# A change to a kernel

A Trainium2 kernel in Tile. Each change is traced through the code before it is run; then its result is given, and at the end why.

## The inputs

From the reference program:

~~~python
D_MODEL = 1024
BATCH = 1
SEQ = 512
DEPTH = 2
GRID_W = 64
CTX_LEN = 256
N_MIXERS = 2
BLOCK = 128
WINDOW = 128
HEAD_DIM = 64
A_HEADS = D_MODEL // HEAD_DIM
A_KV_HEADS = max(1, A_HEADS // 8)
B_HEADS = D_MODEL // (2 * HEAD_DIM)
D_FF = 4 * D_MODEL
N_MOD = 6
ROPE_BASE = 10000.0
LN_EPS = 1e-5
SUBLN_EPS = 1e-5
NEG_INF = -1e30
DEEPNORM_ALPHA = (2 * DEPTH) ** 0.25
DEEPNORM_BETA = (8 * DEPTH) ** -0.25
N_A_LAYERS = (DEPTH + 1) // 2
N_B_LAYERS = DEPTH // 2
kernel_name = 'hybrid_swa_sink_diffattn_dit_block'
_drawn_inputs = setup_inputs
def setup_inputs(seed: int = 0) -> dict:
    key = jax.random.key(seed)
    ks = jax.random.split(key, 32)
    D = D_MODEL
    f32 = jnp.float32
    def nrm(k, shape, fan_in, gain=1.0):
        return jax.random.normal(k, shape, f32) * (gain * fan_in ** -0.5)
    def small(k, shape, s):
        return jax.random.normal(k, shape, f32) * s
    return {
        'x': jax.random.normal(ks[0], (BATCH, SEQ, D), f32),
        'c': jax.random.normal(ks[1], (BATCH, D), f32),
        'ctx': jax.random.normal(ks[2], (BATCH, CTX_LEN, D), f32),
        'c_ctx': jax.random.normal(ks[3], (D,), f32),
        'w_ada': nrm(ks[4], (DEPTH, D, N_MOD * D), D, 0.5),
        'b_ada': small(ks[5], (DEPTH, N_MOD * D), 0.02),
        'ln1_g': 1.0 + small(ks[6], (DEPTH, D), 0.05),
        'ln1_b': small(ks[7], (DEPTH, D), 0.02),
        'ln2_g': 1.0 + small(ks[8], (DEPTH, D), 0.05),
        'ln2_b': small(ks[9], (DEPTH, D), 0.02),
        'a_wq': nrm(ks[10], (N_A_LAYERS, D, A_HEADS * HEAD_DIM), D),
        'a_wk': nrm(ks[11], (N_A_LAYERS, D, A_KV_HEADS * HEAD_DIM), D),
        'a_wv': nrm(ks[12], (N_A_LAYERS, D, A_KV_HEADS * HEAD_DIM), D),
        'a_wo': nrm(ks[13], (N_A_LAYERS, A_HEADS * HEAD_DIM, D), A_HEADS * HEAD_DIM, DEEPNORM_BETA),
        'a_sink': small(ks[14], (N_A_LAYERS, A_HEADS), 1.0),
        'b_wq': nrm(ks[15], (N_B_LAYERS, D, B_HEADS * 2 * HEAD_DIM), D),
        'b_wk': nrm(ks[16], (N_B_LAYERS, D, B_HEADS * 2 * HEAD_DIM), D),
        'b_wv': nrm(ks[17], (N_B_LAYERS, D, B_HEADS * 2 * HEAD_DIM), D),
        'b_wo': nrm(ks[18], (N_B_LAYERS, B_HEADS * 2 * HEAD_DIM, D), B_HEADS * 2 * HEAD_DIM, DEEPNORM_BETA),
        'b_lq1': small(ks[19], (N_B_LAYERS, HEAD_DIM), 0.1),
        'b_lk1': small(ks[20], (N_B_LAYERS, HEAD_DIM), 0.1),
        'b_lq2': small(ks[21], (N_B_LAYERS, HEAD_DIM), 0.1),
        'b_lk2': small(ks[22], (N_B_LAYERS, HEAD_DIM), 0.1),
        'b_subln_g': 1.0 + small(ks[23], (N_B_LAYERS, 2 * HEAD_DIM), 0.05),
        'mlp_w1': nrm(ks[24], (DEPTH, D, D_FF), D),
        'mlp_w2': nrm(ks[25], (DEPTH, D_FF, D), D_FF, DEEPNORM_BETA),
    }
def setup_inputs(seed=0):
    import zlib
    import numpy as np
    out = dict(_drawn_inputs(seed))
    spreads = {}
    factors = {'ctx': 2.971,
     'b_ada': 3.228,
     'a_wq': 5.559,
     'a_wk': 5.555,
     'a_sink': 8.0,
     'b_lq1': 8.0,
     'b_lk1': 8.0,
     'b_lq2': 8.0,
     'b_lk2': 8.0,
     'b_subln_g': 8.0}
    for name, (base, spread) in spreads.items():
        noise = np.random.default_rng([zlib.crc32(name.encode()), seed]).standard_normal(out[name].shape)
        drawn = base * np.exp(spread * noise) if base else spread * noise
        out[name] = __import__('jax').numpy.asarray(drawn.astype(out[name].dtype))
    for name, factor in factors.items():
        out[name] = (out[name] * factor).astype(out[name].dtype)
    return out
~~~

## The kernel

This version passes the check below. Parts that the changes do not touch are left out, as marked.

~~~python
import math
from contextlib import ExitStack
import numpy as np
import concourse.bacc as bacc
import concourse.bass as bass
import concourse.tile as tile
from concourse import mybir
from concourse._compat import with_exitstack
from concourse.bass_utils import run_bass_kernel_spmd
F32 = mybir.dt.float32
F32R = mybir.dt.float32r
AF = mybir.ActivationFunctionType
ALU = mybir.AluOpType
AX = mybir.AxisListType
P = 128
D = 1024
KT = D // P
SEQ = 512
CTX = 256
TOK = SEQ + CTX
NTB = TOK // P
NXB = SEQ // P
HD = 64
A_HEADS = 16
# ... lines 25 to 27 left out
DEPTH = 2
# ... lines 29 to 32 left out
class Flow:
    def __init__(self):
        self.T = 0.0
# ... lines 36 to 38 left out
    def pe(self, us):
        self.T += us
    def use(self, eng, us, after=None):
        s = max(self.busy[eng], self.T if after is None else after)
        self.busy[eng] = s + us
        return s + us + 0.1
    def add(self, gen, prio, ready=0.0):
        self.n += 1
        self.jobs.append([prio, self.n, gen, ready])
    def run(self, filler=None):
        while self.jobs:
            best, soon = None, None
            for j in self.jobs:
                r = j[3]() if callable(j[3]) else j[3]
                if r <= self.T:
                    if best is None or (j[0], j[1]) < (best[0], best[1]):
                        best = j
                elif soon is None or r < soon:
                    soon = r
            if best is None:
                if filler is not None and soon > self.T + 0.5 and next(filler, None) is not None:
                    self.pe(0.87)
                    continue
                assert soon < 1e17, "no job can go on"
                self.T = soon
                continue
            r = next(best[2], None)
            if r is None:
                self.jobs.remove(best)
            else:
                best[3] = r
class Slots:
    def __init__(self, n):
        self.free = [0.0] * n
    def when(self):
        return min(self.free)
    def take(self, until=1e18):
        i = self.free.index(min(self.free))
        self.free[i] = until
        return i
    def give(self, i, t):
        self.free[i] = t
# ... lines 81 to 86 left out
def mm(n):
    return max(n / 2400 + 0.003, 0.108)
NEVER = 1e18
@with_exitstack
def hybrid_block(ctx: ExitStack, tc: tile.TileContext, t: dict, out: bass.AP, dbg=None):
# ... lines 92 to 94 left out
    const = ctx.enter_context(tc.tile_pool(name="const", bufs=1))
    dram = ctx.enter_context(tc.tile_pool(name="dram", bufs=1, space=bass.MemoryType.DRAM))
    wpool = ctx.enter_context(tc.tile_pool(name="wpool", bufs=1))
    bpool = ctx.enter_context(tc.tile_pool(name="bpool", bufs=4))
    small = ctx.enter_context(tc.tile_pool(name="small", bufs=4))
    ps = ctx.enter_context(tc.tile_pool(name="ps", bufs=1, space=PSUM))
    fl = Flow()
    mS = Slots(2)
    mm_ = Slots(4)
    def psS(name):
        return ps.tile([P, 1024], F32, name=name, tag="S", bufs=2)
    def psm(name):
        return ps.tile([P, 512], F32, name=name, tag="m", bufs=4)
    def f(x):
        return x.bitcast(F32)
    def load_const(name, shape, pool=None):
# ... lines 111 to 118 stand in the diff
        l = wpool.tile([P, 1024], F32R, name="w_l", tag="wl", bufs=5)
        nc.vector.tensor_tensor(out=l[:, :n], in0=raw[:, :n], in1=f(h)[:, :n], op=ALU.subtract)
        return h, l
    def mm3(o, lh, ll, rh, rl, start, stop):
        nc.tensor.matmul(out=o, lhsT=lh, rhs=rh, start=start, stop=False)
        nc.tensor.matmul(out=o, lhsT=lh, rhs=rl, start=False, stop=False)
        nc.tensor.matmul(out=o, lhsT=ll, rhs=rh, start=False, stop=stop)
    cT = load_const("cT", [P, KT, 2])
# ... lines 127 to 129 left out
    sig = const.tile([P, KT, 2], F32, name="sig")
    nc.scalar.activation(out=sig, in_=cT, func=AF.Exp, scale=-1.0)
    nc.vector.tensor_scalar(out=sig, in0=sig, scalar1=1.0, scalar2=None, op0=ALU.add)
    nc.vector.reciprocal(out=sig, in_=sig)
    nc.vector.tensor_tensor(out=sig, in0=sig, in1=cT, op=ALU.mult)
    cs = const.tile([P, KT, 2, 2], F32R, name="cs")
    nc.scalar.copy(out=cs[:, :, :, 0], in_=sig)
    nc.vector.tensor_tensor(out=cs[:, :, :, 1], in0=sig, in1=f(cs)[:, :, :, 0], op=ALU.subtract)
    mods = [const.tile([P, 6, KT, 2], F32, name=f"mods{l}") for l in range(DEPTH)]
# ... lines 139 to 149 stand in the diff
                nc.tensor.matmul(out=pr[0:4, :], lhsT=st, rhs=h[:, kk * 512:(kk + 1) * 512],
                                 start=(k == 0), stop=False)
                nc.tensor.matmul(out=pr[0:4, :], lhsT=st, rhs=lo[:, kk * 512:(kk + 1) * 512],
                                 start=False, stop=(k == KT - 1))
            if u < 3:
                yield 1
        rows = adap[0].tile([4, 512], F32, name="ada_rows", tag="ada_rows", bufs=1)
        nc.scalar.copy(out=rows, in_=pr[0:4, :])
        mm_.give(slot, fl.T + 1)
        yield 1
        pt = psm("ada_t")
        mm_.take(fl.T + 1)
        for j in range(4):
            nc.tensor.transpose(out=pt[:, 4 * j:4 * j + 4], in_=rows[:, j * P:(j + 1) * P], identity=ident[0:4, 0:4])
        red = small.tile([P, 4, 2], F32, name="ada_red", tag="ada_red", bufs=2)
        nc.vector.tensor_reduce(out=red, in_=pt[:, 0:16].rearrange("p (k s b) -> p k s b", k=4, s=2),
                                axis=AX.X, op=ALU.add)
        ks = slice(half * 4, half * 4 + 4)
        dst = mods[l][:, m, ks, :]
        nc.vector.tensor_tensor(out=dst, in0=red,
                                in1=badaT[:, l, m, ks].unsqueeze(2).broadcast_to([P, 4, 2]), op=ALU.add)
        if m in (1, 4):
            nc.vector.tensor_scalar(out=dst, in0=dst, scalar1=1.0, scalar2=None, op0=ALU.add)
        if m in (2, 5) and half == 1:
            yield 1
            pg = psm("gate_t")
            mm_.take(fl.T + 1)
            nc.tensor.transpose(out=pg[0:16, 0:P], in_=mods[l][:, m].rearrange("p k s -> p (k s)"), identity=ident)
            gs = adap[0].tile([16, P], F32, name="gate_s", tag="ada_rows", bufs=1)
            nc.scalar.copy(out=gs, in_=pg[0:16, 0:P])
            gd = dram.tile([2, KT, P], F32, name=f"gate_d{l}{m}")
            nc.sync.dma_start(out=gd.rearrange("s k p -> k s p"), in_=gs)
# ... lines 182 to 197 stand in the diff
        g_ = lnT[:, l, ln_g].unsqueeze(2).broadcast_to([P, KT, 2])
        b_ = lnT[:, l, ln_b].unsqueeze(2).broadcast_to([P, KT, 2])
        nc.vector.tensor_tensor(out=A, in0=mods[ml][:, m_sc], in1=g_, op=ALU.mult)
        nc.vector.tensor_tensor(out=B, in0=mods[ml][:, m_sc], in1=b_, op=ALU.mult)
        nc.vector.tensor_tensor(out=B, in0=B, in1=mods[ml][:, m_sh], op=ALU.add)
        return A, B
    def rope(pool, src, tb, G, tag, bufs):
        n = G * HD
        cb = cosT[:, tb:tb + 1, :].broadcast_to([P, G, HD])
        t1 = pool.tile([P, n], F32, name="rope1", tag=tag, bufs=bufs)
        t1 = t1.rearrange("p (g d) -> p g d", d=HD)
        t2 = pool.tile([P, n], F32, name="rope2", tag=tag, bufs=bufs)
        t2 = t2.rearrange("p (g d) -> p g d", d=HD)
        nc.vector.tensor_tensor(out=t1, in0=src, in1=cb, op=ALU.mult)
        nc.vector.tensor_tensor(out=t2[:, :, 0:32], in0=src[:, :, 32:64],
                                in1=sinT[:, tb:tb + 1, 0:32].broadcast_to([P, G, 32]), op=ALU.mult)
        nc.vector.tensor_tensor(out=t2[:, :, 32:64], in0=src[:, :, 0:32],
                                in1=sinT[:, tb:tb + 1, 32:64].broadcast_to([P, G, 32]), op=ALU.mult)
        nc.gpsimd.tensor_tensor(out=t1, in0=t1, in1=t2, op=ALU.add)
        fl.use("D", dve(n))
        fl.use("D", dve(n // 2))
        e = fl.use("D", dve(n // 2))
        return t1, e, fl.use("G", pool2(n), e)
    def bcast_load(pool, src, nm):
        b = pool.tile([P, D], F32, name=nm, tag="bc", bufs=4)
        nc.sync.dma_start(out=b, in_=src.broadcast_to([P, D]))
        return b
# ... lines 225 to 236 left out
    def to_feature_major(pool, xn, tb, hx, A, B, ready):
        s = 0 if tb < NXB else 1
        tok = slice(tb * P, (tb + 1) * P)
        for q in range(2):
            yield mm_.when
            pt = psm("xn_t")
# ... lines 243 to 257 left out
        ready[tb] = fl.T + 2.6
# ... lines 259 to 263 left out
    def hx_tiles(pool, nm, tok=TOK):
        tag = "A" if pool is not bpool else "B"
        return [pool.tile([P, 2, 2, tok], F32R, name=nm, tag=tag, bufs=4) for _ in range(4)]
    def hxs(hx, k, hl, sl):
        return hx[k // 2][:, k % 2, hl, sl]
# ... lines 269 to 274 left out
    def tok_product(pool, src, wsrc, ntb, acc, gates, done):
        for half in range(2):
            W = [wsplit(wsrc(half, u)) for u in range(4)]
            for tb in range(ntb):
                tok = slice(tb * P, (tb + 1) * P)
                yield mm_.when
                pt = psm("y_ps")
                for k in range(KT):
                    h, lo = W[k // 2]
                    c_ = slice((k % 2) * 512, (k % 2) * 512 + 512)
# ... lines 285 to 292 left out
    def scale_inplace(ap, s):
        nc.vector.tensor_scalar(out=ap, in0=ap, scalar1=s, scalar2=None, op0=ALU.mult)
    def mlp(l, hx, ready, apool, pool, ntok, acc, gates, done, extra=None):
        ntb = ntok // P
        parts = [slice(0, 512)] + ([slice(512, ntok)] if ntok > 512 else [])
        for ch in range(4):
            hid = [apool.tile([P, 2, 2, ntok], F32R, name="hid", tag="A", bufs=4) for _ in range(4)]
            state = {}
            def part(ft, i):
                sl = parts[i]
                if i == 0:
                    state[ft] = (wsplit(t["w1"][l, ch * 8 + ft]), psS("h_ps"))
                (h, lo), pt = state[ft]
                for k in range(KT):
                    c_ = slice(k * P, (k + 1) * P)
                    mm3(pt[:, sl], h[:, c_], lo[:, c_], hxs(hx, k, 0, sl), hxs(hx, k, 1, sl), k == 0, k == KT - 1)
                fl.pe(24 * mm(sl.stop - sl.start))
                if i == len(parts) - 1:
                    hd, fi = hid[ft // 2], ft % 2
                    r = pool.tile([P, D], F32, name="relu", tag="xr", bufs=2)
                    nc.scalar.activation(out=r[:, :ntok], in_=pt[:, :ntok], func=AF.Relu)
                    nc.gpsimd.tensor_tensor(out=r[:, :ntok], in0=r[:, :ntok], in1=r[:, :ntok], op=ALU.mult)
                    nc.scalar.copy(out=hd[:, fi, 0], in_=r[:, :ntok])
                    nc.vector.tensor_tensor(out=hd[:, fi, 1], in0=r[:, :ntok], in1=f(hd)[:, fi, 0], op=ALU.subtract)
            if len(parts) == 1:
                order = [(ft, 0) for ft in range(8)]
            else:
                order = [(0, 0), (1, 0), (0, 1), (1, 1)] + [(ft, i) for ft in range(2, 8) for i in range(2)]
            for ft, i in order:
                if ch == 0:
# ... lines 323 to 352 stand in the diff
        nsink = const.tile([P, A_HEADS], F32, name="nsink")
        nc.sync.dma_start(out=nsink, in_=t["a_sink"].broadcast_to([P, A_HEADS]))
        scale_inplace(nsink, -1.0)
        mask = pool.tile([P, 6, P], F32, name="mask", tag="mask")
# ... lines 357 to 363 stand in the diff
        nc.scalar.copy(out=vv[:, 24 * P:], in_=zer[:, 0])
        def vblk(kb, kvh, hl, odd):
            o = ((kb * 2 + kvh) * 2 + hl) * P
            return vv[:, o:o + P] if odd else vv[:, o + HD:o + HD + P]
        def vdst(kb, hl):
            o = kb * 4 * P
            return vv[:, o:o + 4 * P].rearrange("p (k h x) -> p k h x", k=2, h=2)[:, :, hl, HD:P]
# ... lines 371 to 377 stand in the diff
            nc.scalar.copy(out=vdst(tb, 0), in_=vv_)
            nc.vector.tensor_tensor(out=vdst(tb, 1), in0=vv_, in1=f(vdst(tb, 0)), op=ALU.subtract)
# ... lines 380 to 396 stand in the diff
            for g in range(2):
                for hl in range(2):
                    nc.tensor.transpose(out=pk[:, (g * 2 + hl) * P:(g * 2 + hl + 1) * P],
                                        in_=f(stg)[:, hl, g], identity=ident)
            fl.pe(0.43)
            nc.scalar.copy(out=kT[:, :, :, tok], in_=pk[:, 0:512].rearrange("p (g h t) -> p g h t", g=2, h=2))
            e = fl.use("A", act(512))
            mS.take(e)
            kready[tb] = e
        def q_post(half, tb, pt, slot):
            q_ = pt.rearrange("p (g d) -> p g d", d=HD)
            if tb < NXB:
                qr, e, r = rope(pool, q_, tb, 8, "e", EB)
# ... lines 410 to 416 stand in the diff
            r = fl.use("D", dve(512), fl.use("A", act(512), r))
            if tb >= NXB:
                mm_.give(slot, r)
            yield r
            yield mS.when
            pq = psS("qT_ps")
            for j in range(8):
                nc.tensor.transpose(out=pq[:, j * P:(j + 1) * P], in_=f(stg)[:, j], identity=ident)
            fl.pe(0.86)
            for qd in range(2):
                nc.scalar.activation(out=qT[half * 2 + qd][:, tb],
                                     in_=pq[:, qd * 512:(qd + 1) * 512].rearrange("p (h t) -> p h t", h=4),
                                     func=AF.Copy, scale=-SCALE)
                e = fl.use("A", act(512))
# ... lines 431 to 450 stand in the diff
                    tok = slice(tb * P, (tb + 1) * P)
                    yield mm_.when
                    pt = psm("q_ps")
                    for k in range(KT):
                        h, lo = W[k // 2]
                        c_ = slice((k % 2) * 512, (k % 2) * 512 + 512)
# ... lines 457 to 469 stand in the diff
            nl = len(lat) * P
            W_ = nl + CTX
            tok = slice(tb * P, (tb + 1) * P)
            kvh = qd // 2
            yield lambda: (max([qready[(kvh, tb)]] + [kready[b] for b in kbs])
                           if len(qready) == 2 * NTB and st0["done"] >= n - 1 else NEVER)
            es, esl = [], []
            ready = 0
            for j in range(4):
# ... lines 479 to 484 stand in the diff
                        nc.tensor.matmul(out=sp[:, 512 - nl:512], lhsT=qT[qd][:, tb, j],
                                         rhs=kT[:, kvh, hl, lat[0] * P:lat[0] * P + nl],
                                         start=(hl == 0), stop=(hl == 1))
                        fl.pe(mm(nl))
                for hl in range(2):
# ... lines 490 to 496 stand in the diff
                    eo = eo.rearrange("p (a b k) -> p a b k", a=2, b=2)
                    si = si.rearrange("p (a b k) -> p a b k", a=2, b=2)
                else:
                    mk = mask.rearrange("p a b -> p (a b)")[:, 5 * P - W_:5 * P]
# ... lines 501 to 518 stand in the diff
            po = psm("o_ps")
            oslot = mm_.take()
            pend = None
            def av(i, kb, pt_):
                for odd in range(2):
                    c_ = slice(odd * 256, odd * 256 + 256)
                    mm3(po[:, 0:256], vblk(kb, kvh, 0, odd), vblk(kb, kvh, 1, odd), pt_[:, 0, c_], pt_[:, 1, c_],
                        i == 0 and odd == 0, i == len(kbs) - 1 and odd == 1)
                fl.pe(6 * mm(256))
            for i, kb in enumerate(kbs):
                yield lambda: max(mm_.when(), xS.when())
                pp = psm("pT_ps")
# ... lines 531 to 537 stand in the diff
                mm_.take(r)
                xi = xS.take()
                if i == len(kbs) - 1:
                    for q_ in esl:
                        eS.give(q_, fl.T)
                if pend is not None:
                    yield pend[3]
                    av(*pend[:3])
                    xS.give(pend[4], fl.T)
                pend = (i, kb, pt_, r, xi)
                yield 0
            yield pend[3]
            av(*pend[:3])
            xS.give(pend[4], fl.T)
            st0["done"] += 1
            po_ = po[:, 0:256].rearrange("p (a q) -> p a q", a=2)
            nc.scalar.copy(out=oT[qd][:, :, 0, tok], in_=po_)
            nc.vector.tensor_tensor(out=oT[qd][:, :, 1, tok], in0=po_, in1=f(oT[qd])[:, :, 0, tok], op=ALU.subtract)
# ... lines 556 to 565 stand in the diff
        acc = [pool.tile([P, D], F32, name="acc0", tag="acc", bufs=NTB) for _ in range(NTB)]
        for tb in range(NTB):
            nc.sync.dma_start(out=acc[tb], in_=t["xtok"][tb])
            scale_inplace(acc[tb], ALPHA)
        gx = bcast_load(pool, gate_d[(0, 2)][0:1], "g1x")
        gc = bcast_load(pool, gate_d[(0, 2)][1:2], "g1c")
        lg = bcast_load(pool, lnrow[0, 0:1], "l1g")
        lb = bcast_load(pool, lnrow[0, 1:2], "l1b")
        scale_inplace(lg, ALPHA)
        scale_inplace(lb, ALPHA)
        A, B = affine(0, 0, 1, 0, 3, 4, "m0")
        hx = hx_tiles(bpool, "hx0m")
        ready = [NEVER] * NTB
        def done1(tb):
            fl.add(ln_job(pool, acc[tb], tb, hx, A, B, ready, lambda xn, a, b: residual(xn, a, lg, lb)), 0)
        def main0():
            yield from tok_product(pool, oT, lambda half, u: t["a_wo"][half, u], NTB, acc, (gx, gc), done1)
# ... lines 583 to 591 stand in the diff
                st2["A"], st2["B"] = affine(0, 2, 3, 1, 0, 1, "a1")
                st2["hx"] = hx_tiles(bpool, "hx1")
                st2["g"] = bcast_load(pool, lnrow[0, 2:3], "l2g")
                st2["b"] = bcast_load(pool, lnrow[0, 3:4], "l2b")
                scale_inplace(st2["g"], ALPHA)
                scale_inplace(st2["b"], ALPHA)
# ... lines 598 to 601 left out
            fl.add(ln_job(pool, acc[tb], tb, st2["hx"], st2["A"], st2["B"], ready2, res), 0)
        st2 = {}
        ready2 = [NEVER] * NTB
        fl.add(main0(), 2)
        fl.run()
        need((1, 2), (1, 3), (1, 4), (1, 5))
    l0.close()
    hx = st2["hx"]
    apool = ctx.enter_context(tc.tile_pool(name="apool1", bufs=4, reuse_waits="tile"))
    oT = hx_tiles(apool, "oT1", SEQ)
    selT = load_const("selT", [P, 4, 4])
    id4 = const.tile([4, 4], F32R, name="id4")
    nc.scalar.copy(out=id4, in_=ident[0:4, 0:4])
    sublg = load_const("sublnT", [P, 1])
    scale_inplace(sublg, 1.0 - LAM_INIT)
    with tc.tile_pool(name="attn1", bufs=1, reuse_waits="tile") as pool:
        EB1 = 5
        lamv = pool.tile([P, 4, HD], F32, name="lamv", tag="e", bufs=EB1)
        nc.sync.dma_start(out=lamv.rearrange("p a d -> p (a d)"), in_=t["lamv"].broadcast_to([P, 4 * HD]))
# ... lines 621 to 628 left out
        raws = []
# ... lines 630 to 633 left out
        def post1(hd_, tb, pt, slot, R):
            tok = slice(tb * P, (tb + 1) * P)
# ... lines 636 to 661 left out
            pk = psm("kT_ps")
# ... lines 663 to 682 left out
        def proj1():
            for hd_ in range(B_HEADS):
                yield lambda: 0 if st["att"] >= hd_ - 2 else NEVER
                W = [wsplit(t["b_w"][hd_, u], 768) for u in range(4)]
# ... lines 687 to 693 left out
                for tb in range(NTB):
                    tok = slice(tb * P, (tb + 1) * P)
                    c0 = 0 if tb < NXB else P
                    yield lambda: max(mm_.when(), ready2[tb])
                    pt = psm("qkv_ps")
                    slot = mm_.take()
                    for k in range(KT):
                        h, lo = W[k // 2]
                        c_ = slice((k % 2) * 384 + c0, (k % 2) * 384 + 384)
# ... lines 703 to 709 left out
                fl.add(att1(hd_, R), 0)
        def att1(hd_, R):
            kH, kL, qTt, vt = R["kH"], R["kL"], R["qT"], R["vt"]
            yield lambda: max(R["ready"])
            es, ers = [], []
            S = {"av": None}
            def scores(qb):
                em = []
                for tt in range(2):
                    yield lambda: max(mS.when(), eS1.when())
                    ei = eS1.take()
                    sp = psS("s_ps")
                    lq = qTt[:, tt, qb * P:(qb + 1) * P]
                    hs = slice(tt * HD, tt * HD + HD)
                    for c0, c1 in ((0, 512), (512, TOK)):
                        nc.tensor.matmul(out=sp[:, c0:c1], lhsT=lq, rhs=kH[:, tt, c0:c1], start=True, stop=False)
                        nc.tensor.matmul(out=sp[:, c0:c1], lhsT=lq[hs], rhs=kL[hs, c0:c1], start=False, stop=True)
                        fl.pe(2 * mm(c1 - c0))
                    nm = small.tile([P, 1], F32, name="nm", tag="nm")
                    nc.vector.tensor_reduce(out=nm, in_=sp[:, 0:TOK], axis=AX.X, op=ALU.min)
                    e = pool.tile([P, TOK], F32, name="e1", tag="e", bufs=EB1)
                    sm = small.tile([P, 1], F32, name="sm", tag="sm")
                    nc.scalar.activation(out=e, in_=sp[:, 0:TOK], func=AF.Exp, scale=-1.0, bias=nm, accum_out=sm)
                    rc = small.tile([P, 1], F32, name="rc", tag="rc")
                    nc.vector.reciprocal(out=rc, in_=sm)
                    em.append((e, rc, ei))
                    r = fl.use("A", act(TOK) + 0.2, fl.use("D", dve(TOK)))
                    mS.take(r)
# ... lines 738 to 744 stand in the diff
                r = fl.use("D", dve(TOK) + 0.1, r)
                es.append((e0, i0))
                eS1.give(i1, r)
                ers.append(r)
            def av(kp, qp, pt_):
                for a in range(2):
                    kb = kp * 2 + a
                    c_ = slice(a * 256, a * 256 + 256)
                    mm3(po[:, qp * 256:(qp + 1) * 256], vt[:, kb, 0], vt[:, kb, 1], pt_[:, 0, c_], pt_[:, 1, c_],
                        kb == 0, kb == 5)
                fl.pe(6 * mm(256))
            def tr(qp):
                pend = None
                for kp in range(3):
                    yield lambda: max(mm_.when(), xS1.when())
                    pp = psm("pT_ps")
# ... lines 761 to 767 left out
                    pt_ = pool.tile([P, 2, 512], F32R, name="pT", tag="x4", bufs=2)
                    nc.scalar.copy(out=pt_[:, 0], in_=pp)
                    nc.vector.tensor_tensor(out=pt_[:, 1], in0=pp, in1=f(pt_)[:, 0], op=ALU.subtract)
                    r = fl.use("D", dve(512), fl.use("A", act(512)))
                    mm_.take(r)
                    xi = xS1.take()
# ... lines 774 to 847 left out
            for g in range(NG):
# ... lines 849 to 859 left out
                mm_.take(fl.use("D", dve(512)))
                o_ = oT[hh // 2]
                nc.scalar.copy(out=o_[:, hh % 2, 0], in_=orw)
                nc.vector.tensor_tensor(out=o_[:, hh % 2, 1], in0=orw, in1=f(o_)[:, hh % 2, 0], op=ALU.subtract)
                yield 0
        fl.add(proj1(), 2)
        fl.run()
    with tc.tile_pool(name="mlp1", bufs=1, reuse_waits="tile") as pool:
        acc = [pool.tile([P, D], F32, name="acc1", tag="acc", bufs=NXB) for _ in range(NXB)]
        for tb in range(NXB):
            nc.sync.dma_start(out=acc[tb], in_=x_spill[tb])
        gx = bcast_load(pool, gate_d[(1, 2)][0:1], "g1x")
        lg = bcast_load(pool, lnrow[1, 0:1], "l1g")
        lb = bcast_load(pool, lnrow[1, 1:2], "l1b")
        scale_inplace(lg, ALPHA)
        scale_inplace(lb, ALPHA)
        A, B = affine(1, 0, 1, 1, 3, 4, "m1")
        hx = hx_tiles(bpool, "hx1m", SEQ)
        ready = [NEVER] * NXB
        def done3(tb):
            fl.add(ln_job(pool, acc[tb], tb, hx, A, B, ready, lambda xn, a, b: residual(xn, a, lg, lb)), 0)
        def done4(tb):
            if tb == 0:
                st2["g"] = bcast_load(pool, lnrow[1, 2:3], "l2g")
                st2["b"] = bcast_load(pool, lnrow[1, 3:4], "l2b")
            xn = normalise(pool, acc[tb])
            residual(xn, acc[tb], st2["g"], st2["b"])
            nc.sync.dma_start(out=out[tb * P:(tb + 1) * P], in_=acc[tb])
        def main1():
# ... lines 889 to 897 stand in the diff
    rows = SEQ // GRID_W
    row = np.repeat(np.arange(rows, dtype=np.float32), GRID_W)
    col = np.tile(np.arange(GRID_W, dtype=np.float32), rows)
    nf = HD // 4
    inv = (np.float32(ROPE_BASE) ** (-np.arange(nf, dtype=np.float32) / np.float32(nf))).astype(np.float32)
    ang = np.concatenate([row[:, None] * inv, col[:, None] * inv], axis=-1)
    c, s = np.cos(ang).astype(np.float32), np.sin(ang).astype(np.float32)
    def lay(a):
        return np.ascontiguousarray(a.reshape(NXB, P, HD).transpose(1, 0, 2))
    return lay(np.concatenate([c, c], -1)), lay(np.concatenate([-s, s], -1))
def _layout(i):
# ... lines 909 to 912 left out
    r["xtok"] = C(xx.reshape(NTB, P, D))
    r["xT"] = C(xx.T.reshape(KT, P, TOK).transpose(1, 0, 2))
    r["cT"] = C(np.stack([a["c"][0], a["c_ctx"]], -1).reshape(KT, P, 2).transpose(1, 0, 2))
    r["w_ada"] = C(a["w_ada"].reshape(2, 4, 2, P, 6, 2, 512).transpose(0, 4, 5, 1, 3, 2, 6).reshape(2, 6, 2, 4, P, 1024))
    r["badaT"] = C(a["b_ada"].reshape(2, 6, KT, P).transpose(3, 0, 1, 2))
    ln = np.stack([a["ln1_g"], a["ln1_b"], a["ln2_g"], a["ln2_b"]], 1)
    r["lnrow"] = C(ln)
    r["lnT"] = C(ln.reshape(2, 4, KT, P).transpose(3, 0, 1, 2))
    r["a_wkv"] = C(np.concatenate([a["a_wk"][0], a["a_wv"][0]], -1).reshape(2, 4, P, 256).transpose(0, 2, 1, 3)
                   .reshape(2, P, 1024))
    def half(w):
        return C(w.reshape(4, 2, P, 2, 512).transpose(3, 0, 2, 1, 4).reshape(2, 4, P, 1024))
    r["a_wq"] = half(a["a_wq"][0])
# ... lines 926 to 956 left out
~~~

## The check

Each version is built for the chip and then run in the instruction-level simulator with its race detector on. The run must end, and the outputs must be finite and agree with the reference within bounds. A version can fail by a data race, a semaphore race, a deadlock, NaN or inf, wrong values, a read of memory that it has not written, or a refusal by the build. The simulator fills memory that was never written with NaN and refuses most reads of bytes that still belong to an earlier tile. Tile gives a tile its slot at its first write; tiles of one tag take their slots in the order in which the code first writes them, while other ready work may be reordered; a deadlock over slots is found when the kernel is built.

## Change 1, to the kernel above

~~~diff
--- before.py
+++ after.py
@@ -111,8 +111,9 @@
         tl = (pool or const).tile(shape, F32, name="c_" + name, tag="c_" + name)
         nc.sync.dma_start(out=tl, in_=t[name])
         return tl
-    def wsplit(src, n=1024):
-        raw = wpool.tile([P, 1024], F32, name="w_raw", tag="raw", bufs=2)
+    def wsplit(src, n=1024, raw=None):
+        if raw is None:
+            raw = wpool.tile([P, 1024], F32, name="w_raw", tag="raw", bufs=2)
         nc.sync.dma_start(out=raw[:, :n], in_=src)
         h = wpool.tile([P, 1024], F32R, name="w_h", tag="wh", bufs=5)
         nc.scalar.copy(out=h[:, :n], in_=raw[:, :n])
@@ -139,11 +140,11 @@
     gate_d = {}
     ada_done = set()
     adap = []
-    def ada_half(l, m, half):
+    def ada_half(l, m, half, raws=None):
         pr = psm("ada_ps")
         slot = mm_.take()
         for u in range(4):
-            h, lo = wsplit(t["w_ada"][l, m, half, u])
+            h, lo = wsplit(t["w_ada"][l, m, half, u], raw=next(raws) if raws else None)
             for kk in range(2):
                 k = 2 * u + kk
                 st = cs[:, k].rearrange("p a b -> p (a b)")
@@ -182,16 +183,19 @@
             gate_d[(l, m)] = gd.rearrange("s k p -> s (k p)")
         if half == 1:
             ada_done.add((l, m))
-    def ada_stream(lms):
+    def ada_stream(lms, raws=None):
         for l, m in lms:
             for half in range(2):
-                yield from ada_half(l, m, half)
+                yield from ada_half(l, m, half, raws)
     def run_all(g):
         while next(g, None) is not None:
             fl.pe(0.87)
     def need(*lms):
         while not all(x in ada_done for x in lms):
             assert next(filler, None) is not None or all(x in ada_done for x in lms)
+    def filler24():
+        while not {(0, 2), (0, 3), (0, 4)} <= ada_done:
+            yield next(filler)
     def affine(l, ln_g, ln_b, ml, m_sh, m_sc, nm):
         A = const.tile([P, KT, 2], F32, name=f"A{nm}")
         B = const.tile([P, KT, 2], F32, name=f"B{nm}")
@@ -323,30 +327,43 @@
                     yield lambda: max(ready[b] for b in range(parts[i].start // P, parts[i].stop // P))
                 part(ft, i)
                 if extra is not None and i == 0:
-                    next(extra, None)
+                    for _ in range(3):
+                        next(extra, None)
                 yield 0
+            if ch == 0:
+                gates = gates()
             yield from tok_product(pool, hid, lambda half, u: t["w2"][l, ch, half, u], ntb, acc, gates,
                                    done if ch == 3 else (lambda tb: None))
     l0 = ExitStack()
     apool = l0.enter_context(tc.tile_pool(name="apool0", bufs=4, reuse_waits="tile"))
     adap.append(l0.enter_context(tc.tile_pool(name="adap", bufs=1)))
     badaT = load_const("badaT", [P, DEPTH, 6, KT], adap[0])
-    run_all(ada_stream([(0, 1), (0, 0)]))
+    raw6 = [bpool.tile([P, 3, 1024], F32, name="raw6", tag="B", bufs=4) for _ in range(2)]
+    run_all(ada_stream([(0, 1), (0, 0)], iter([raw6[i // 3 % 2][:, i % 3] for i in range(16)])))
     filler = ada_stream([(0, m) for m in (2, 4, 3, 5)] + [(1, m) for m in (1, 0, 2, 4, 3, 5)])
     hx = hx_tiles(apool, "hx0")
     with tc.tile_pool(name="attn0", bufs=1, reuse_waits="tile") as pool:
-        EB, ES = 7, 644
+        EB, ES = 5, 644
+        xraw = [bpool.tile([P, 4, TOK], F32, name="xraw", tag="B", bufs=4) for _ in range(2)]
         for k in range(KT):
-            raw = [pool.tile([P, 512], F32, name="xraw", tag="e", bufs=EB) for _ in range(2)]
-            for s, sl in ((0, slice(0, SEQ)), (1, slice(SEQ, TOK))):
-                n = sl.stop - sl.start
-                rw = raw[s][:, 0:n]
-                nc.sync.dma_start(out=rw, in_=t["xT"][:, k, sl])
-                nc.vector.tensor_scalar(out=rw, in0=rw, scalar1=mods[0][:, 1, k, s:s + 1],
-                                        scalar2=mods[0][:, 0, k, s:s + 1], op0=ALU.mult, op1=ALU.add)
-                nc.scalar.copy(out=hx[k // 2][:, k % 2, 0, sl], in_=rw)
-                nc.vector.tensor_tensor(out=hx[k // 2][:, k % 2, 1, sl], in0=rw,
-                                        in1=f(hx[k // 2])[:, k % 2, 0, sl], op=ALU.subtract)
+            nc.sync.dma_start(out=xraw[k // 4][:, k % 4], in_=t["xT"][:, k])
+        Wkv = [wsplit(t["a_wkv"][u]) for u in range(2)]
+        for k in range(KT):
+            hk = hx[k // 2][:, k % 2]
+            xk = xraw[k // 4][:, k % 4]
+            sc, sh = mods[0][:, 1, k], mods[0][:, 0, k]
+            nc.scalar.activation(out=hk[:, 0, 0:SEQ], in_=xk[:, 0:SEQ], func=AF.Identity, scale=sc[:, 0:1],
+                                 bias=sh[:, 0:1])
+            nc.vector.tensor_scalar(out=xk[:, 0:SEQ], in0=xk[:, 0:SEQ], scalar1=sc[:, 0:1], scalar2=sh[:, 0:1],
+                                    op0=ALU.mult, op1=ALU.add)
+            nc.vector.tensor_tensor(out=hk[:, 1, 0:SEQ], in0=xk[:, 0:SEQ], in1=f(hk)[:, 0, 0:SEQ], op=ALU.subtract)
+            nc.gpsimd.tensor_tensor(out=xk[:, SEQ:TOK], in0=xk[:, SEQ:TOK], in1=sc[:, 1:2].broadcast_to([P, CTX]),
+                                    op=ALU.mult)
+            nc.gpsimd.tensor_tensor(out=xk[:, SEQ:TOK], in0=xk[:, SEQ:TOK], in1=sh[:, 1:2].broadcast_to([P, CTX]),
+                                    op=ALU.add)
+            nc.scalar.copy(out=hk[:, 0, SEQ:TOK], in_=xk[:, SEQ:TOK])
+            nc.gpsimd.tensor_tensor(out=hk[:, 1, SEQ:TOK], in0=xk[:, SEQ:TOK], in1=f(hk)[:, 0, SEQ:TOK],
+                                    op=ALU.subtract)
         cosT = load_const("cosT", [P, NXB, HD])
         sinT = load_const("sinT", [P, NXB, HD])
         lnT = load_const("lnT", [P, DEPTH, 4, KT])
@@ -357,7 +374,7 @@
         nc.sync.dma_start(out=mask, in_=t["mask"])
         kT = pool.tile([P, 2, 2, TOK], F32R, name="kT0", tag="kT0")
         vv = pool.tile([P, 24 * P + HD], F32R, name="v0", tag="v0")
-        zer = pool.tile([P, 1, HD], F32, name="zer", tag="x4", bufs=2)
+        zer = pool.tile([P, 1, HD], F32, name="zer", tag="x4", bufs=3)
         nc.vector.memset(zer, 0.0)
         nc.scalar.copy(out=vv[:, 0:24 * P].rearrange("p (b x) -> p b x", x=P)[:, :, 0:HD],
                        in_=zer.broadcast_to([P, 24, HD]))
@@ -371,7 +388,7 @@
         qT = [bpool.tile([P, NTB, 4, P], F32R, name="qT0", tag="B", bufs=4) for _ in range(4)]
         kready = {}
         qready = {}
-        def kv_post(tb, pt, slot):
+        def kv_post(tb, pt, slot, sl):
             tok = slice(tb * P, (tb + 1) * P)
             kk_ = pt[:, 0:P].rearrange("p (g d) -> p g d", d=HD)
             vv_ = pt[:, P:2 * P].rearrange("p (g d) -> p g d", d=HD)
@@ -380,17 +397,17 @@
             e = fl.use("D", dve(128), fl.use("A", act(128)))
             if tb < NXB:
                 kr, e, r = rope(pool, kk_, tb, 2, "e", EB)
-                mm_.give(slot, e)
+                sl.give(slot, e)
             else:
                 kr, r = kk_, e
-            stg = pool.tile([P, 1024], F32R, name="kstg", tag="x4", bufs=2)
+            stg = pool.tile([P, 1024], F32R, name="kstg", tag="x4", bufs=3)
             stg = stg[:, 0:512].rearrange("p (h g u d) -> p h g u d", h=2, g=2, u=2)
             krb = kr.unsqueeze(2).broadcast_to([P, 2, 2, HD])
             nc.scalar.copy(out=stg[:, 0], in_=krb)
             nc.vector.tensor_tensor(out=stg[:, 1], in0=krb, in1=f(stg)[:, 0], op=ALU.subtract)
             r = fl.use("D", dve(256), fl.use("A", act(256), r))
             if tb >= NXB:
-                mm_.give(slot, r)
+                sl.give(slot, r)
             yield r
             yield mS.when
             pk = psS("kT_ps")
@@ -410,7 +427,7 @@
                 mm_.give(slot, e)
             else:
                 qr, r = q_, fl.T
-            stg = pool.tile([P, 1024], F32R, name="qstg", tag="x4", bufs=2)
+            stg = pool.tile([P, 1024], F32R, name="qstg", tag="x4", bufs=3)
             stg = stg.rearrange("p (g u d) -> p g u d", g=8, u=2)
             nc.scalar.copy(out=stg[:, :, 0], in_=qr)
             nc.vector.tensor_tensor(out=stg[:, :, 1], in0=qr, in1=f(stg)[:, :, 0], op=ALU.subtract)
@@ -431,20 +448,19 @@
             mS.take(e)
             qready[(half, tb)] = e
         def proj():
-            W = [wsplit(t["a_wkv"][u]) for u in range(2)]
+            pts = [psm("kv_ps") for _ in range(4)] + [psS("kv_ps") for _ in range(2)]
+            slots = [mm_.take() for _ in range(4)] + [mS.take() for _ in range(2)]
+            for k in range(KT):
+                h, lo = Wkv[k // 4]
+                c_ = slice((k % 4) * 256, (k % 4) * 256 + 256)
+                for tb in range(NTB):
+                    tok = slice(tb * P, (tb + 1) * P)
+                    mm3(pts[tb][:, 0:256], hxs(hx, k, 0, tok), hxs(hx, k, 1, tok), h[:, c_], lo[:, c_],
+                        k == 0, k == KT - 1)
+                fl.pe(18 * mm(256))
             for tb in range(NTB):
-                tok = slice(tb * P, (tb + 1) * P)
-                yield mm_.when
-                pt = psm("kv_ps")
-                for k in range(KT):
-                    h, lo = W[k // 4]
-                    c_ = slice((k % 4) * 256, (k % 4) * 256 + 256)
-                    mm3(pt[:, 0:256], hxs(hx, k, 0, tok), hxs(hx, k, 1, tok), h[:, c_], lo[:, c_],
-                        k == 0, k == KT - 1)
-                fl.pe(24 * mm(256))
-                fl.add(kv_post(tb, pt, mm_.take()), 1)
-                next(filler, None)
-                yield 0
+                fl.add(kv_post(tb, pts[tb], slots[tb], mm_ if tb < 4 else mS), 1)
+            yield 0
             for half in range(2):
                 W = [wsplit(t["a_wq"][half, u]) for u in range(4)]
                 for tb in range(NTB):
@@ -457,13 +473,20 @@
                         mm3(pt, hxs(hx, k, 0, tok), hxs(hx, k, 1, tok), h[:, c_], lo[:, c_], k == 0, k == KT - 1)
                     fl.pe(24 * mm(512))
                     fl.add(q_post(half, tb, pt, mm_.take()), 1)
-                    for _ in range(3):
-                        next(filler, None)
-                        fl.pe(0.87)
                     yield 0
         oT = hx_tiles(apool, "oT0")
-        eS = Slots(EB)
-        xS = Slots(2)
+        EX = 4
+        eS = Slots(EB + EX)
+        xS = Slots(3)
+        ebig = {}
+        def etile(i, qd):
+            if i < EB:
+                return pool.tile([P, ES], F32, name="e0", tag="e", bufs=EB)
+            key = min(qd, 1)
+            if key not in ebig:
+                p_, tag = (apool, "A") if key == 0 else (bpool, "B")
+                ebig[key] = p_.tile([P, EX, ES], F32, name="ebig", tag=tag, bufs=4)
+            return ebig[key][:, i - EB]
         def group(n, tb, qd):
             lat = [kb for kb in (tb - 1, tb, tb + 1) if 0 <= kb < NXB] if tb < NXB else []
             kbs = lat + [4, 5]
@@ -479,6 +502,7 @@
                 yield lambda: max(mS.when(), eS.when())
                 hd_ = qd * 4 + j
                 esl.append(eS.take())
+                e = etile(esl[-1], qd)
                 sp = psS("s_ps")
                 for hl in range(2):
                     if nl:
@@ -490,7 +514,6 @@
                     nc.tensor.matmul(out=sp[:, 512:512 + CTX], lhsT=qT[qd][:, tb, j],
                                      rhs=kT[:, kvh, hl, SEQ:TOK], start=(hl == 0), stop=(hl == 1))
                     fl.pe(mm(CTX))
-                e = pool.tile([P, ES], F32, name="e0", tag="e", bufs=EB)
                 eo, si = e[:, 0:W_], sp[:, 512 - nl:512 + CTX]
                 if tb == NXB - 1:
                     mk = mask.rearrange("p (a b) k -> p a b k", a=2)[:, :, 0:2]
@@ -501,18 +524,17 @@
                 nm = small.tile([P, 1], F32, name="nm", tag="nm")
                 nc.vector.tensor_tensor_reduce(out=eo, in0=si, in1=mk, scale=1.0, scalar=nsink[:, hd_:hd_ + 1],
                                                op0=ALU.add, op1=ALU.min, accum_out=nm)
-                nc.gpsimd.tensor_scalar(out=e[:, W_:W_ + 1], in0=nm, scalar1=0.0, scalar2=nsink[:, hd_:hd_ + 1],
-                                        op0=ALU.mult, op1=ALU.add)
+                nc.vector.tensor_tensor(out=e[:, W_:W_ + 1], in0=nsink[:, hd_:hd_ + 1], in1=nm, op=ALU.max)
                 sm = small.tile([P, 1], F32, name="sm", tag="sm")
                 nc.scalar.activation(out=e[:, 0:W_ + 1], in_=e[:, 0:W_ + 1], func=AF.Exp, scale=-1.0, bias=nm,
                                      accum_out=sm)
                 nc.vector.reciprocal(out=sm, in_=sm)
-                nc.gpsimd.tensor_scalar(out=e[:, 0:W_], in0=e[:, 0:W_], scalar1=sm, scalar2=None, op0=ALU.mult)
+                nc.gpsimd.tensor_tensor(out=e[:, 0:W_], in0=e[:, 0:W_], in1=sm.broadcast_to([P, W_]), op=ALU.mult)
                 es.append(e)
                 r = fl.use("D", dve(W_))
                 mS.take(r)
                 r = fl.use("D", 0.1, fl.use("A", act(W_) + 0.2, r))
-                ready = fl.use("G", W_ / 1200 + 0.1, r)
+                ready = fl.use("G", W_ * 0.0019 + 0.1, r)
                 yield 0
             yield lambda: ready
             yield mm_.when
@@ -531,7 +553,7 @@
                 for c, j in enumerate((0, 2, 1, 3)):
                     nc.tensor.transpose(out=pp[:, c * P:(c + 1) * P], in_=es[j][:, i * P:(i + 1) * P], identity=ident)
                 fl.pe(0.43)
-                pt_ = pool.tile([P, 2, 512], F32R, name="pT", tag="x4", bufs=2)
+                pt_ = pool.tile([P, 2, 512], F32R, name="pT", tag="x4", bufs=3)
                 nc.scalar.copy(out=pt_[:, 0], in_=pp)
                 nc.vector.tensor_tensor(out=pt_[:, 1], in0=pp, in1=f(pt_)[:, 0], op=ALU.subtract)
                 r = fl.use("D", dve(512), fl.use("A", act(512)))
@@ -556,10 +578,10 @@
             mm_.give(oslot, fl.use("D", dve(256), fl.use("A", act(256))))
         st0 = {"done": 0}
         for i in range(24):
-            fl.add(group(i, i // 4, i % 4), i / 100)
+            fl.add(group(i, i % 6, i // 6), i / 100)
         fl.add(proj(), 2)
-        fl.run(filler)
-    need((0, 2), (0, 3), (0, 4), (0, 5))
+        fl.run(filler24())
+    need((0, 2), (0, 3), (0, 4))
     lnrow = t["lnrow"]
     x_spill = dram.tile([NXB, P, D], F32, name="x_spill")
     with tc.tile_pool(name="mlp0", bufs=1, reuse_waits="tile") as pool:
@@ -583,9 +605,10 @@
             while any(r >= NEVER for r in ready[:NXB]):
                 yield lambda: max(ready[:NXB])
             yield 0
-            g2x = bcast_load(pool, gate_d[(0, 5)][0:1], "g2x")
-            g2c = bcast_load(pool, gate_d[(0, 5)][1:2], "g2c")
-            yield from mlp(0, hx, ready, apool, pool, TOK, acc, (g2x, g2c), done2, filler)
+            yield from mlp(0, hx, ready, apool, pool, TOK, acc, g2, done2, filler)
+        def g2():
+            need((0, 5))
+            return [bcast_load(pool, gate_d[(0, 5)][s:s + 1], f"g2{s}") for s in range(2)]
         def done2(tb):
             if tb == 0:
                 need((1, 0), (1, 1))
@@ -738,7 +761,7 @@
                     if tt == 0:
                         yield 0
                 (e0, r0, i0), (e1, r1, i1) = em
-                nc.gpsimd.tensor_scalar(out=e0, in0=e0, scalar1=r0, scalar2=None, op0=ALU.mult)
+                nc.gpsimd.tensor_tensor(out=e0, in0=e0, in1=r0.broadcast_to([P, TOK]), op=ALU.mult)
                 nl_ = small.tile([P, 1], F32, name="nl", tag="nl")
                 nc.vector.tensor_tensor(out=nl_, in0=r1, in1=nlam, op=ALU.mult)
                 nc.vector.scalar_tensor_tensor(out=e0, in0=e1, scalar=nl_, in1=e0, op0=ALU.mult, op1=ALU.add)
@@ -889,9 +912,9 @@
             yield from tok_product(pool, oT, lambda half, u: t["b_wo"][half, u], NXB, acc, (gx,), done3)
             while any(r >= NEVER for r in ready):
                 yield lambda: max(ready)
-            g2x = bcast_load(pool, gate_d[(1, 5)][0:1], "g2x")
             yield 0
-            yield from mlp(1, hx, ready, apool, pool, SEQ, acc, (g2x,), done4)
+            yield from mlp(1, hx, ready, apool, pool, SEQ, acc,
+                           lambda: [bcast_load(pool, gate_d[(1, 5)][0:1], "g2x")], done4)
         fl.add(main1(), 2)
         fl.run()
 def _rope_tables():
~~~

### Trace

**Step 1. Hunks in order.**
- `wsplit`: optional `raw` argument replacing the "raw" tile.
- `ada_half`/`ada_stream`: pass an iterator `raws`.
- `filler24`: new generator; stops after (0,2), (0,3), (0,4).
- `mlp`: three `next(extra, None)`; `gates = gates()` at `ch == 0`.
- Prologue: `raw6` and `xraw`, two tiles each, bpool tag "B" (4 slots); `EB` 7→5; `hx` built by Scalar, Vector and GpSimd; `Wkv` split early.
- `zer`, `kstg`, `qstg`, `pT`: tag "x4" from 2 to 3 bufs.
- `kv_post`: takes `sl`, the Slots object to give back to.
- `proj`: six kv accumulators open at once, four in PSUM tag "m", two in tag "S"; no filler calls.
- `eS` has 9 entries, `xS` 3; `ebig` in tag "A" or "B".
- Softmax operations: `e` obtained earlier, sink column by Vector max, normalisation by GpSimd `tensor_tensor`.
- Group order `i % 6, i // 6`; `need` without (0,5); `g2` in mlp0; layer 1 scaling and its gate lambda.

**Step 2. `raw6`.** The stream over two modulations makes 2·2·4 = 16 `wsplit` calls, and the iterator holds 16 slices. A list iterator is truthy, so `if raws` holds. Slice 0 is tile 0 row 0, slice 6 is tile 0 row 0 again; the second DMA follows the readers of the first through dependencies on the same tile. Size 3·1024·4 = 12288 B, equal to an `hx` tile (2·2·768·4). Nothing is read unwritten.

**Step 3. `xraw` and `hx`.** `xraw` is 4·768·4 = 12288 B. For k=0 it is `xraw[0][:, 0]`, for k=7 `xraw[1][:, 3]`. Each is written in full by one DMA from `t["xT"][:, k]`, 768 columns. The Scalar Identity reads `xk[:, 0:SEQ]` before Vector overwrites it in place; Tile orders the write after the read. GpSimd touches SBUF only. The low half subtracts the rounded high half from the same affine. Values close.

**Step 4. Filler.** `filler24` calls `next(filler)` while three modulations are missing. The stream still has (0,5) and layer 1 behind them, so it does not run out there. Each `ada_half` yields 1, which `run` accepts as not None.

**Step 5. kv accumulators in PSUM.** The six tiles are two per S pair of banks (columns 0:256 only) and one bank per m tile, so no two accumulation groups share a bank; `k == 0` starts each one. The Trainium skill's PSUM page says a start matmul clears bits over its own 2 KiB bank, which is harmless here. `Wkv[k // 4]` with columns `(k % 4) * 256` covers k = 0..7.

**Step 6. Who holds which slots after `proj`'s first step?** `slots` takes four of `mm_` and both of `mS`, each until 1e18. S has `bufs=2`, so `kv_ps` of tb 4 and tb 5 hold both S slots. Then six `kv_post` jobs are added at priority 1, `ready` 0.0, and `proj` yields.

**Step 7. Running the jobs by hand.** `kv_post(0)` runs without a yield through the v copies, `rope`, and the two writes of `kstg`; it then meets `yield r` and `yield mS.when`. `mS.when()` is min(1e18, 1e18), so no `pk = psS("kT_ps")` can be emitted. `kv_post(1)`, `(2)`, `(3)` do the same, giving back `mm_` slots only. `kv_post(4)` is the first to call `mS.give`, under `if tb >= NXB`, and that line stands after its own `kstg` writes. Hence the emitted order is kstg0, kstg1, kstg2, kstg3, kstg4 written before any `pk` transpose. `kv_post(5)` still has `ready` 0.0.

**Step 8. Does "x4" have room?** Tag "x4" has `bufs=3`. `zer` is finished once its copies into `vv` are done, so three slots serve kstg0, 1, 2. kstg3 needs kstg0's release. The readers of kstg0 include the transposes `in_=f(stg)[:, hl, g]` into `pk`. Those need an S slot for `pk`, the third S tile in this stretch.

**Step 9. Can an S slot come free first?** For tb 4, `kr, r = kk_, e`, and `kk_` is a view of `pt`. So `nc.scalar.copy(out=stg[:, 0], in_=krb)` and the subtraction after it read the PSUM tile directly. `kv_ps(4)` is released only after kstg4 has been written. kstg4 comes after kstg3 in tag order and needs a slot of its own, freed only by kstg1's transposes. `kv_ps(5)` likewise waits for kstg5. The circle is:
- kstg3 waits for kstg0's transposes;
- these wait for `pk` to get an S slot;
- the S slots wait for the kstg4 or kstg5 writes;
- these wait for x4 slots behind kstg3.

**Step 10. Could reordering break the circle?** Other ready work may move, but first writes within "x4" keep code order, and so do those within "S". Even if kstg4 could pass kstg3, all three x4 slots are held by kstg0 to kstg2, none of which can be read out without an S slot. The old `proj` used only `psm` for kv, so `pk` had S slots free; that is the protection the new code gives up. No unseen line intervenes: `kv_post` is printed entire as far as its `psS` call.

**Step 11. Remaining places.** In `etile`, `ebig` key 0 takes an A slot after `hx0`. oT0[3], the fifth tile to want one of the four A slots, arrives at group 18, long after the qd 0 groups end. `ebig` key 1 takes qT[0]'s B slot; group 5's scores precede group 6's by priority. `e[:, W_]` becomes max(nsink, nm); nm is a minimum that includes nsink, so this equals nsink. `g2` calls `need((0, 5))` before loading the gates, after `gx` and `gc` have had their last read. In attn0, "e" loses 2·2592 B and "x4" gains 4096 B, so the space there shrinks. None of these stands earlier than step 9.

**Step 12. Weighing.** The slot cycle over "x4" and "S" is met at the first kv stage and does not depend on timing. A deadlock over slots is found at build. The forecast is a deadlock, with no competing fault found.

Verdict before the run: it deadlocks (chance of passing: 4 in 100).

### Result

The version deadlocked.

~~~text
DeadlockException: Deadlock detected!
Tile kstg_591 (needed by I-592, InstTensorCopy from kernel.py::406) is waiting for a slot of tag 'x4' of pool 'attn0' (bufs=3); all of that tag's slots are held by kstg_558, kstg_569, kstg_580.
Tile w_h_939 (needed by I-940, InstTensorCopy from kernel.py::119) is waiting for a slot of tag 'wh' of pool 'wpool' (bufs=5); all of that tag's slots are held by w_h_606, w_h_612, w_h_618, w_h_624, w_h_933.
Tile w_raw_949 (needed by I-950, InstDMACopy from kernel.py::117) is waiting for a slot of tag 'raw' of pool 'wpool' (bufs=2); all of that tag's slots are held by w_raw_937, w_raw_943.
Tile kT_ps_718 (needed by I-719, InstMatmult from kernel.py::416) is waiting for a slot of tag 'S' of pool 'ps' (bufs=2); all of that tag's slots are held by kv_ps_404, kv_ps_405.
If the tiles on a line above must be live at the same time, raise bufs= for their tag or give some of them another tag.
  line 976, in kernel: with tile.TileContext(nc) as tc:
~~~

## Trying a fix

Steps 7 to 9 found this: kstg_591 (tb 3) waits on kstg_558, 569 and 580, while kT_ps_718 waits on kv_ps_404 and 405. The w_h_939 and w_raw_949 waits look consequent. Repair: run the two S-held blocks first, so both S slots come free.

~~~diff
--- before.py
+++ after.py
@@ -459,5 +459,5 @@
                         k == 0, k == KT - 1)
                 fl.pe(18 * mm(256))
-            for tb in range(NTB):
+            for tb in (4, 5, 0, 1, 2, 3):
                 fl.add(kv_post(tb, pts[tb], slots[tb], mm_ if tb < 4 else mS), 1)
             yield 0
~~~

kstg of tb 4, 5 and 0 now take the three x4 slots. Writing the first two frees both S slots, so their transposes can run and free x4 for tb 1 and 2; kstg0's transposes then free it for tb 3. Ropes still stack up in the five e slots, but each kstg write frees its rope tile, and no transpose of tb 4 or 5 needs one. Slot and space totals are unchanged; the main risk is a later fault over ebig or the fillers that the deadlock hid. Chance of passing: 86 in 100.

The patched version passed the check.

The run confirms the cause and that the patch cures it at its root: the same six accumulators and slots remain, and only the order of the jobs changes. It gives up no part of the change. `q_post` needs no such mending, since its accumulators are in "m". The run does not prove each hunk alone, and the patched version was not run on a chip.

## Why change 1 failed

The stated rule on slots decides this, with the code: a tile gets its slot at its first write, and tiles of one tag are first written in code order. A first write queued later in a full tag therefore cannot overtake the earlier ones, and a slot of another tag whose release waits on that write stays held until they have been made. Before the change the kv accumulators came from `psm` alone, so none of them held a slot of "S" that `pk` needed to drain "x4".

On a chip. The build stops while the instructions are being ordered, so no program exists and nothing reaches a chip.

The trace in hindsight. The forecast was right, by the real cause. Steps 7 to 9 decided it, and the message and the passing run bear them out. Recounted: 16 slices, 12288 B, six accumulators, 5184 B lost against 4096 B gained. Step 5 is wrong in one phrase: there are not two accumulators per S pair of banks, since each S tile has its own pair of banks and holds one; its conclusion that no two groups share a bank stands. Step 11's remark on the last read of `gx` and `gc` rests partly on left-out lines of `tok_product`. The build failure alone leaves step 11 untested; the patched version keeps those lines and passes. The trace named no second fault, and the patched run showed none.

To carry over. When a change puts tiles into a tag whose slots the jobs that read them also need, follow what must happen before each holder is released, including first writes queued in another tag, and compare the live tiles with bufs in both tags.
